# A change to a kernel

A Trainium2 kernel in Tile. Each change is traced through the code before it is run; then its result is given, and at the end why.

## The inputs

From the reference program:

~~~python
D_MODEL = 1024
BATCH = 1
SEQ = 1024
DEPTH = 1
DEC_BATCH = 1
DEC_SEQ = 32
PAST_LEN = 512
CHUNK = 64
MIX_WIDTH = D_MODEL
GLA_WIDTH = MIX_WIDTH // 2
GLA_HEADS = 4
GLA_DV = GLA_WIDTH // GLA_HEADS
GLA_DK = GLA_DV // 2
GLA_KEY_WIDTH = GLA_HEADS * GLA_DK
GLA_RANK = 16
GLA_GATE_TEMP = 16.0
GMLP_WIDTH = MIX_WIDTH - GLA_WIDTH
GMLP_GROUPS = 4
GMLP_GROUP_DIM = GMLP_WIDTH // GMLP_GROUPS
GMLP_CHUNK = 128
D_FF = 4 * D_MODEL
N_IN = 2 * GLA_KEY_WIDTH + 2 * GLA_WIDTH + GLA_RANK + 2 * GMLP_WIDTH
DN_ALPHA = (2 * DEPTH) ** 0.25
DN_BETA = (8 * DEPTH) ** -0.25
LN_EPS = 1e-5
RMS_EPS = 1e-6
kernel_name = "hybrid_gla_gmlp_streaming_encoder_step"
_first_inputs = setup_inputs
_narrow_inputs = setup_inputs
~~~

The reference program's inputs, by name, type and shape:

~~~text
x_prompt: float32 [1, 1024, 1024]
x_sample: float32 [1, 32, 1024]
state_gla: float32 [1, 1, 4, 64, 128]
c_prompt: float32 [1, 1024]
c_sample: float32 [1, 1024]
ln_in_g: float32 [1024]
ln_in_b: float32 [1024]
w_ada: float32 [1, 1024, 6144]
b_ada: float32 [1, 6144]
w_in: float32 [1, 1024, 2576]
w_gate2: float32 [1, 16, 256]
b_gate2: float32 [1, 256]
gla_norm_g: float32 [1, 128]
gmlp_ln_g: float32 [1, 512]
gmlp_ln_b: float32 [1, 512]
w_spatial: float32 [1, 4, 128, 128]
b_spatial: float32 [1, 4, 128]
w_o: float32 [1, 1024, 1024]
b_o: float32 [1, 1024]
ln1_g: float32 [1, 1024]
ln1_b: float32 [1, 1024]
w_up: float32 [1, 1024, 4096]
b_up: float32 [1, 4096]
w_down: float32 [1, 4096, 1024]
b_down: float32 [1, 1024]
ln2_g: float32 [1, 1024]
ln2_b: float32 [1, 1024]
~~~

## The kernel

This version passes the check below. Parts that the changes do not touch are left out, as marked.

~~~python
import math
from contextlib import ExitStack
import numpy as np
import concourse.bacc as _bacc
import concourse.bass as bass
import concourse.tile as tile
from concourse import mybir
from concourse.bass_utils import run_bass_kernel_spmd as _run
F32 = mybir.dt.float32
F32R = mybir.dt.float32r
U32 = mybir.dt.uint32
AF = mybir.ActivationFunctionType
# ... lines 13 to 16 left out
P = 128
D = 1024
T = 1056
KT = 8
ALPHA = 2.0 ** 0.25
LN_EPS = 1e-5
RMS_EPS = 1e-6
GCLAMP = -640.0
RSH = 2.0 ** -16
BLK = [(0, 384), (384, 384), (768, 288)]
WIN = [[(0, 128, 0), (128, 128, 0), (256, 128, 0)],
       [(0, 128, 0), (128, 128, 0), (256, 128, 0)],
       [(0, 128, 0), (128, 128, 0), (256, 32, 1)]]
SEG = [[(0, 384, 0)], [(0, 384, 0)], [(0, 256, 0), (256, 32, 1)]]
# ... lines 31 to 37 left out
U_Q, U_K, U_R, U_ZU, U_V, U_ZV, U_O, U_UP, U_DN, U_ADA = 0, 2, 4, 8, 12, 16, 20, 28, 60, 92
NU = 92 + 48
class Order:
    def __init__(self):
        self.now = 0.0
        self.streams = []
    def add(self, gen, prio):
        s = [prio, self.now, gen, None]
        self.streams.append(s)
        self.streams.sort(key=lambda x: x[0])
        return s
    def run(self, until):
        while until in self.streams:
            best = None
            for s in self.streams:
                if s[3] is not None and not s[3]():
                    continue
                if s[1] <= self.now:
                    best = s
                    break
                if best is None or s[1] < best[1]:
                    best = s
            assert best is not None, "no stream can go on"
            self.now = max(self.now, best[1])
            best[3] = None
            try:
                r = next(best[2])
            except StopIteration:
                self.streams.remove(best)
# ... lines 67 to 72 stand in the diff
def cost(n):
    return max(n / 2.4, 106.0) + 2.0
def build(tc, io):
    nc = tc.nc
    V, S, G, PE, DM = nc.vector, nc.scalar, nc.gpsimd, nc.tensor, nc.sync
    order = Order()
    ctx = ExitStack()
    with ctx:
        ctx.enter_context(tc.manual_schedule())
        cst = ctx.enter_context(tc.tile_pool(name="cst", bufs=1))
        actp = ctx.enter_context(tc.tile_pool(name="actp", bufs=1))
        dram = ctx.enter_context(tc.tile_pool(name="dram", bufs=1, space=DRAM))
# ... lines 85 to 90 stand in the diff
        DM.dma_start(pv, io["pv"])
        ident = cst.tile([P, P], F32, name="ident")
        DM.dma_start(ident, io["ident"])
        mhalf = cst.tile([P, 1], F32, name="mhalf")
        V.memset(mhalf, -0.5)
# ... lines 96 to 98 left out
        def colb(ap, w):
            return ap.rearrange("p (k o) -> p k o", o=1).to_broadcast([P, w, 2])
        def bc2(name, k=0, w=None):
            w = w or PV[name][1]
            return colb(col(name, k, w), w)
        def split(hl, st):
            S.copy(hl[:, 0], st)
            V.tensor_tensor(hl[:, 1], st, hl[:, 0].bitcast(F32), ALU.subtract)
        class Units:
            def __init__(self, us):
                self.us, self.raw, self.hl, self.i = us, [], [], 0
            def ahead(self, nl, ns):
                while len(self.raw) < min(nl, len(self.us)) or len(self.hl) < min(ns, len(self.us)):
                    if len(self.raw) - len(self.hl) < 2 and len(self.raw) < min(nl, len(self.us)):
                        st = wp.tile([P, 1024], F32, tag="wst", name="wst", bufs=2)
                        DM.dma_start(st, io["w"][self.us[len(self.raw)]])
                        self.raw.append(st)
                    else:
                        hl = wp.tile([P, 2, 1024], F32R, tag="whl", name="whl", bufs=3)
                        split(hl, self.raw[len(self.hl)])
                        self.hl.append(hl)
            def get(self, u, n=1):
                assert self.us[self.i] == u, (self.us[self.i], u)
                r0 = self.i
                self.i += n
                self.ahead(r0 + 5, r0 + 3)
                return self.hl[r0:self.i] if n > 1 else self.hl[r0]
# ... lines 126 to 130 left out
        def ada_half(pt, h, units):
            for k in range(KT):
                g = k % 4
                PE.matmul(pt[32 * g:32 * g + 32, 256 * h:256 * h + 256], sc[:, k],
                          units[k // 4][:, 256 * (k % 4):256 * (k % 4) + 256],
                          start=(k < 4), stop=(k >= 4), tile_position=(0, 32 * g))
        def ada_ev(pt, pool, bufs):
            ev = pool.tile([P, 512], F32, tag="ge", name="adaev", bufs=bufs)
            V.tensor_copy(ev, pt)
            return ev
        def ada_fin(ev, t0s):
            tp = mm()
            for t in range(4):
                PE.transpose(tp[:, 128 * t:128 * t + 128], ev[:, 128 * t:128 * t + 128], ident)
            tv = tp.rearrange("p (t g c) -> p t c g", t=4, g=4)
            for h, t0 in enumerate(t0s):
                dst = mod[:, t0:t0 + 2, :]
                V.tensor_reduce(dst, tv[:, 2 * h:2 * h + 2, 0:2, :], AX.X, ALU.add)
                V.tensor_tensor(dst, dst, bc2("b_ada", t0, 2), ALU.add)
        def modc(c, k=0, w=8):
            return mod[:, 8 * c + k:8 * c + k + w, :]
        def vec(name):
            return cst.tile([P, KT, 2], F32, name=name)
        def row_stats(src, n):
# ... lines 155 to 160 left out
            G.tensor_scalar(rs[:n], mv[:n, 1:2], LN_EPS, None, ALU.add)
            G.tensor_tensor(rs[:n], rs[:n], mhalf[:n], ALU.pow)
            nb = sm.tile([P, 1], F32, tag="nb", name="nb")
            V.tensor_scalar(nb[:n], mv[:n, 0:1], rs[:n], -1.0, ALU.mult, ALU.mult)
            return rs, nb
        def turn(tiles, b, k):
            pt = mm()
            for (off, n, _), t in zip(WIN[b], tiles):
                PE.transpose(pt[:, off:off + n], t[:n, 128 * k:128 * k + 128], ident[:n, :n])
# ... lines 170 to 178 stand in the diff
        def fm_mm(pt, hl, act, n, korder, done):
            ks = list(korder)
            for i, k in enumerate(ks):
                for j, (a, b_) in enumerate(PASS):
                    PE.matmul(pt[:, :n], hl[:, a, 128 * k:128 * k + 128], act[:, b_, k, :n],
                              start=(i == 0 and j == 0), stop=(i == 7 and j == 2))
                if i % 2 == 1:
                    if i == 7:
                        done(pt)
                    yield 6 * cost(n), 0
        def fm_tile(hl, act, n, done, korder=range(KT)):
            yield from fm_mm(mm(), hl, act, n, korder, done)
        def tm_part(pt, hls, act, off, n, width, ks):
            per = 1024 // width
            for k in ks:
                hl, kk = hls[k // per], k % per
                for j, (a, b_) in enumerate(PASS):
                    PE.matmul(pt[:n, :width], act[:, a, k, off:off + n],
                              hl[:, b_, width * kk:width * kk + width],
                              start=(k == 0 and j == 0), stop=(k == 7 and j == 2))
# ... lines 199 to 204 stand in the diff
                      + [U_K, U_Q, U_V, U_V + 1, U_K + 1, U_Q + 1, U_V + 2, U_V + 3]
                      + [U_O + m for m in range(8)] * 3 + [U_UP + m for m in range(4)])
        for g in range(7):
            main_units += [U_DN + 4 * g, U_UP + 4 * g + 4, U_DN + 4 * g + 1, U_UP + 4 * g + 5,
                           U_DN + 4 * g + 2, U_DN + 4 * g + 3, U_UP + 4 * g + 6, U_UP + 4 * g + 7]
        main_units += [U_DN + 28 + dp for dp in range(4)] * 3
        wu = Units(main_units)
# ... lines 212 to 236 stand in the diff
                    if not stage:
                        f = actp.tile([P, 2, 1024], F32, tag="fm0", name="st3")
                        stage.extend([f[:, 0], f[:, 1]])
# ... lines 240 to 408 stand in the diff
            DM.dma_start(wg2, io["w_g2"])
            DM.dma_start(msk, io["msk"])
            def consts_b():
                V.tensor_copy(wgr[:, :, 0:16], wgl)
                V.tensor_tensor(wgr[:, :, 16:32], wgl, wgr[:, :, 0:16].bitcast(F32), ALU.subtract)
                G.memset(ones, 1.0)
                G.memset(cb_[:, 0:1], 1.0)
                G.memset(cb_[:, 1:2], RMS_EPS * RSH)
                G.memset(cb_[:, 2:3], 0.5 * math.log(RSH))
                for t in att_t + cmp_t:
                    G.memset(t, 0.0)
            class Pair:
                def __init__(self, p):
                    self.p = p
                    self.q, self.k, self.v, self.b, self.dd = [], [], [], [], []
                    self.st = [pb.tile([P, 128], F32, name=f"st{p}{c}") for c in range(2)]
                    DM.dma_start(self.st[1], io["state"][128 * p:128 * p + 128])
                    self.elem = 0
                    self.out = 0
# ... lines 428 to 447 stand in the diff
                    pt = mm()
                    for k in range(KT):
# ... lines 450 to 456 stand in the diff
                hl = wu.get((U_Q if which == "q" else U_K) + pr.p)
                for b in range(3):
                    n = BLK[b][1]
                    if pr.p and b > 0:
                        yield lambda: prs[0].elem >= 3 * b
                    def done(pt):
                        t = pb.tile([P, 384], F32, tag=which, name=which, bufs=4)
                        if which == "q":
                            S.mul(t[:, :n], pt[:, :n], 0.125)
                        else:
                            S.copy(t[:, :n], pt[:, :n])
                        lst.append(t)
                    yield from fm_tile(hl, hT[b], n, done)
            def proj_v(pr):
                hls = wu.get(U_V + 2 * pr.p, 2)
                for b in range(3):
                    for wi, (off, n, c) in enumerate(WIN[b]):
                        if pr.p:
                            yield lambda: prs[0].out > 3 * b + wi
                        pt = mm()
                        for ks in ((0, 1, 2, 3), (4, 5, 6, 7)):
                            tm_part(pt, hls, hT[b], off, n, 256, ks)
                            if ks[0]:
                                t = pb.tile([P, 256], F32, tag="v", name="v", bufs=9)
                                S.copy(t[:n], pt[:n, :256])
                                pr.v.append(t)
                            yield 12 * cost(256), 0
            def gate(pr):
                p = pr.p
                for b in range(3):
# ... lines 487 to 493 stand in the diff
                    S.activation(e[:, :n], e[:, :n], AF.Exp, scale=-1.0)
                    S.activation(e[:, :n], e[:, :n], AF.Ln, bias=cb_[:, 0:1])
                    g = tmp384("g")
                    V.tensor_scalar(g[:, :n], pt[:, :n], bg, 0.0, ALU.add, ALU.min)
                    V.tensor_tensor(g[:, :n], g[:, :n], e[:, :n], ALU.subtract)
                    bb = pb.tile([P, 384], F32, tag="b", name="b", bufs=4)
                    for off, w, _ in WIN[b]:
                        V.tensor_tensor_scan(bb[:, off:off + w], ones[:, :w], g[:, off:off + w], 0.0, ALU.mult, ALU.add)
                    dd = pb.tile([P, 2, 384], F32, tag="dd", name="dd", bufs=2)
# ... lines 503 to 505 left out
                    G.tensor_tensor(dv[0][:, :, 1:2], gv[:, :, 1:2], gv[:, :, 1:2], ALU.subtract)
                    G.tensor_scalar(dv[0][:, :, 0:1], gv[:, :, 1:2], -1.0, None, ALU.mult)
                    G.tensor_scalar(dv[0][:, :, 2:3], gv[:, :, 2:3], 1.0, None, ALU.mult)
                    G.tensor_tensor(dv[0][:, :, 3:4], gv[:, :, 2:3], gv[:, :, 3:4], ALU.add)
                    G.tensor_scalar(dd[:, 1, :n], dd[:, 0, :n], -1.0, None, ALU.mult)
                    pr.b.append(bb)
                    pr.dd.append(dd)
                    yield 4 * cost(n), 0
            R16 = 1.0 / 16.0
            LV = (64, 32, 16, 8, 4)
            def elem(pr, b, wi):
                off, w, _ = WIN[b][wi]
# ... lines 518 to 550 left out
            def gram(pr, b, wi, zx):
                off, w, c = WIN[b][wi]
# ... lines 553 to 587 left out
            def outp(pr, b, wi, zx, ak, o):
                off, w, c = WIN[b][wi]
                z, x, el = zx
                att, ks = ak
                vt = pr.v[3 * b + wi]
                st = pr.st[c]
                first = (c == 0 and b == 0 and wi == 0)
                ds = mm()
                for hd in range(2):
                    PE.matmul(ds[64 * hd:64 * hd + 64, :128], ks[:w, 64 * hd:64 * hd + 64],
                              vt[:w, 128 * hd:128 * hd + 128], start=True, stop=True, tile_position=(0, 64 * hd))
                for hd in range(2):
                    ov = o[hd][:, off:off + w]
                    r = slice(64 * hd, 64 * hd + 64)
                    if not first:
                        PE.matmul(ov, st[r], x[r, 3, :w], start=True, stop=False, tile_position=(64 * hd, 0))
                    PE.matmul(ov, vt[:w, 128 * hd:128 * hd + 128], att[:w, hd, :w], start=first, stop=True)
                if first:
                    V.tensor_copy(st, ds[:, :128])
                else:
                    V.scalar_tensor_tensor(st, st, el, ds[:, :128], ALU.mult, ALU.add)
                if c == 1 or (b == 2 and wi == 1):
                    DM.dma_start(io["st_s" if c else "st_p"][128 * pr.p:128 * pr.p + 128], st)
                pr.out += 1
            def gla_norm(pr, b, obs):
# ... lines 613 to 619 stand in the diff
                for hd in range(2):
                    ob, sq = obs[hd], sqs[hd]
                    ms = mm()
                    PE.matmul(ms[:, :n], ones, sq[:, :n], start=True, stop=True)
# ... lines 624 to 630 stand in the diff
                pr.normed += 1
            def gla(pr):
                nxt = None
                for b in range(3):
                    o = [psb.tile([P, 512], F32, tag="o", name="o", bufs=2) for _ in range(2)]
                    for wi in range(3):
# ... lines 637 to 641 left out
                        w = WIN[b][wi][1]
                        ak = gram(pr, b, wi, zx)
                        j = 3 * b + wi + 1
# ... lines 645 to 649 left out
                        outp(pr, b, wi, zx, ak, o)
                        if wi == 2:
                            n = BLK[b][1]
# ... lines 653 to 661 left out
            def ada_stream():
                for i in range(8):
                    cb = (8, 10, 16, 18, 12, 14, 20, 22)[i]
                    pt = mm()
                    for h in range(2):
# ... lines 667 to 673 left out
                        if h == 1:
                            ev = ada_ev(pt, pb, 1)
# ... lines 676 to 682 left out
            def mod_vectors():
                V.tensor_scalar(G1, modc(2), 1.0, None, ALU.add)
                V.tensor_tensor(gb1, G1, bc2("b_o"), ALU.mult)
                V.scalar_tensor_tensor(a2, modc(4), 1.0, bc2("ln1_g"), ALU.add, ALU.mult)
                V.scalar_tensor_tensor(c2, modc(4), 1.0, bc2("ln1_b"), ALU.add, ALU.mult)
                V.tensor_tensor(c2, c2, modc(3), ALU.add)
                V.tensor_scalar(G2, modc(5), 1.0, None, ALU.add)
                V.tensor_tensor(c3, G2, bc2("b_down"), ALU.mult)
                V.scalar_tensor_tensor(c3, bc2("ln1_b"), ALPHA, c3, ALU.mult, ALU.add)
                V.tensor_scalar(ag1, col("ln1_g", 0, 8), ALPHA, None, ALU.mult)
            mhl, y = [None] * 3, [None] * 3
            KO = (4, 5, 6, 7, 0, 1, 2, 3)
            def mix_split(b):
                yield lambda: prs[1].normed > b
                t = actp.tile([P, 2, KT, BLK[b][1]], F32R, tag=f"act{b}", name=f"mhl{b}")
                for k in KO:
                    S.copy(t[:, 0, k], mix[b][:, k])
                    V.tensor_tensor(t[:, 1, k], mix[b][:, k], t[:, 0, k].bitcast(F32), ALU.subtract)
                    yield 0, 500
                mhl[b] = t
                y[b] = actp.tile([P, KT, BLK[b][1]], F32, tag=f"fm{b}", name=f"y{b}")
            def out_proj(b, pool):
                yield lambda: mhl[b] is not None
# ... lines 706 to 712 stand in the diff
                            S.activation(y[b][:, m, off:off + w], pt[:, off:off + w], AF.Identity,
                                         scale=G1[:, m, c:c + 1], bias=gb1[:, m, c:c + 1])
# ... lines 715 to 723 stand in the diff
                yield from proj_qk(prs[0], "k")
                yield from proj_qk(prs[0], "q")
                order.add(gla(prs[0]), 2)
                yield from proj_v(prs[0])
                yield from proj_qk(prs[1], "k")
                yield from proj_qk(prs[1], "q")
                order.add(gate(prs[1]), 1)
                g1 = order.add(gla(prs[1]), 3)
                yield from proj_v(prs[1])
                yield lambda: ada_done[0] == 8
                mod_vectors()
                for b in range(3):
                    order.add(mix_split(b), 4)
                yield from out_proj(0, pb)
                yield lambda: mhl[2] is not None
            m = order.add(main_b(), 6)
            order.add(ada_stream(), 5)
            order.run(m)
# ... lines 742 to 747 stand in the diff
                for hf in range(2):
                    pt = mm()
                    for kk in range(4):
                        PE.transpose(pt[:n, 128 * kk:128 * kk + 128], src[:, 4 * hf + kk, off:off + n], ident)
                    pts.append(pt)
                rs, nb = row_stats([pt[:n] for pt in pts], n)
                t = pd.tile([P, D], F32, tag="row", name="row", bufs=4)
                for hf in range(2):
                    S.activation(t[:n, 512 * hf:512 * hf + 512], pts[hf][:n], AF.Identity, scale=rs[:n], bias=nb[:n])
                return t
            def norm1(b):
                tl = []
                for off, n, _ in WIN[b]:
                    tl.append(to_rows(y[b], off, n))
                    yield 900, 3000
                yield 0, 2500
                h2b = actp.tile([P, 2, KT, BLK[b][1]], F32R, tag=f"act{b}", name=f"h2{b}")
                accb = actp.tile([P, KT, BLK[b][1]], F32, tag=f"fm{b}", name=f"acc{b}")
                for k in range(KT):
                    pt = turn(tl, b, k)
                    tmp = pd.tile([P, 384], F32, tag="tmp", name="t2", bufs=3)
                    split_affine(h2b, pt, k, b, a2, c2, tmp)
# ... lines 770 to 775 left out
            def up_tile(hl, m, f, b):
                s0, n = BLK[b]
                def done(pt):
                    t = pd.tile([P, 384], F32, tag="tmp", name="rl", bufs=3)
                    S.activation(t[:, :n], pt[:, :n], AF.Relu, bias=col("b_up", m))
                    V.tensor_tensor(t[:, :n], t[:, :n], t[:, :n], ALU.mult)
                    S.copy(f[:, 0, s0:s0 + n], t[:, :n])
                    V.tensor_tensor(f[:, 1, s0:s0 + n], t[:, :n], f[:, 0, s0:s0 + n].bitcast(F32), ALU.subtract)
# ... lines 784 to 787 left out
            def up(m, fs):
                hl = wu.get(U_UP + m)
# ... lines 790 to 793 left out
            def down(g, dp, fs, bs):
                hl = wu.get(U_DN + 4 * g + dp)
# ... lines 796 to 857 left out
def _units(i):
    w_in, w_o = _np(i["w_in"])[0], _np(i["w_o"])[0]
    w_up, w_dn, w_ada = _np(i["w_up"])[0], _np(i["w_down"])[0], _np(i["w_ada"])[0]
    def fm(w):
# ... lines 862 to 870 left out
    return np.ascontiguousarray(np.concatenate(parts, 0))
def _pv(i):
    cols = []
    for n, (_, w) in PV.items():
        a = _np(i[{"c_p": "c_prompt", "c_s": "c_sample"}.get(n, n)]).reshape(w, 128)
        cols.append(a.T)
    return np.ascontiguousarray(np.concatenate(cols, 1))
def _masks():
    j = np.arange(128)[:, None] % 32
    t = np.arange(32)[None, :]
    m = np.zeros((128, 4, 32), np.uint32)
# ... lines 882 to 885 left out
def kernel(**i):
    f = lambda a: np.ascontiguousarray(a)
    w_in = _np(i["w_in"])[0]
    wg2 = _np(i["w_gate2"])[0]
    ins = {
        "x": f(np.concatenate([_np(i["x_prompt"])[0], _np(i["x_sample"])[0]], 0)),
        "w": _units(i),
# ... lines 893 to 899 stand in the diff
        "wsT": f(_np(i["w_spatial"])[0].transpose(2, 0, 1)),
        "trilT": f(np.triu(np.ones((128, 128), np.float32))),
        "msk": _masks(),
        "state": f(_np(i["state_gla"]).reshape(256, 128)),
# ... lines 904 to 906 left out
    outs = {"y_p": (1024, D), "y_s": (32, D), "st_p": (256, 128), "st_s": (256, 128), "v_s": (32, 512)}
    nc = _bacc.Bacc("TRN2", target_bir_lowering=False, num_devices=1)
    io, arrays = {}, {}
    for n, a in ins.items():
        arrays[f"in_{n}_dram"] = a
        io[n] = nc.dram_tensor(f"in_{n}_dram", a.shape, mybir.dt.from_np(a.dtype), kind="ExternalInput").ap()
    for k, (n, s) in enumerate(outs.items()):
        io[n] = nc.dram_tensor(f"out_{k}_dram", s, F32, kind="ExternalOutput").ap()
    with tile.TileContext(nc) as tc:
        build(tc, io)
    r = _run(nc, [arrays], core_ids=[0])
    g = [r.results[0][f"out_{k}_dram"] for k in range(len(outs))]
    return (g[0].reshape(1, 1024, D), g[1].reshape(1, 32, D), g[2].reshape(1, 1, 4, 64, 128),
            g[3].reshape(1, 1, 4, 64, 128), g[4].reshape(1, 1, 32, 512))
~~~

## The check

Each version is built for the chip and then run in the instruction-level simulator with its race detector on. The run must end, and the outputs must be finite and agree with the reference within bounds. A version can fail by a data race, a semaphore race, a deadlock, NaN or inf, wrong values, a read of memory that it has not written, or a refusal by the build. The simulator fills memory that was never written with NaN and refuses most reads of bytes that still belong to an earlier tile. Tile gives a tile its slot at its first write; tiles of one tag take their slots in the order in which the code first writes them, while other ready work may be reordered; a deadlock over slots is found when the kernel is built. The race detector takes semaphore waits and drains, with what follows from them, as order. Queue order serves between TensorE's matmuls and transposes, except in the row-tile case below; on another engine it does not order a compute instruction's write after an earlier compute instruction's read, whatever the distance. It also counts as data races, when nothing orders them, two engines on one PSUM bank and 32-partition quadrant, reads included; two matmuls from different row tiles of one tiling mode into one bank and quadrant; and two Pool instructions in which different Q7 cores both read or both write the same 16 partitions, the cores being counted from each operand's start partition. A wait on an engine's compute instruction covers its earlier compute instructions. Most reads of SBUF or PSUM bytes last written under another tensor's name are refused, padding included.

## Change 1, to the kernel above

~~~diff
--- before.py
+++ after.py
@@ -67,6 +67,8 @@
                 continue
             if callable(r):
                 best[3] = r
+            elif isinstance(r, float):
+                best[1] = max(self.now, r)
             else:
                 self.now += r[0]
                 best[1] = self.now + r[1]
@@ -85,6 +87,7 @@
         sm = ctx.enter_context(tc.tile_pool(name="sm", bufs=4))
         wp = ctx.enter_context(tc.tile_pool(name="wp", bufs=1))
         cur = {}
+        bufs_of = {"t1": 2, "tmp": 2}
         def mm():
             return cur["ps"].tile([P, 512], F32, tag="mm", name="mm", bufs=cur["mm"])
         pv = cst.tile([P, NPV], F32, name="pv")
@@ -170,9 +173,11 @@
             return pt
         def split_affine(dst, pt, k, b, av, cv, tmp):
             for off, n, c in SEG[b]:
-                a_, c_ = av[:, k, c:c + 1], cv[:, k, c:c + 1]
-                S.activation(dst[:, 0, k, off:off + n], pt[:, off:off + n], AF.Identity, scale=a_, bias=c_)
-                V.tensor_scalar(tmp[:, off:off + n], pt[:, off:off + n], a_, c_, ALU.mult, ALU.add)
+                V.tensor_scalar(tmp[:, off:off + n], pt[:, off:off + n], av[:, k, c:c + 1], cv[:, k, c:c + 1],
+                                ALU.mult, ALU.add)
+            for off, n, c in SEG[b]:
+                S.activation(dst[:, 0, k, off:off + n], pt[:, off:off + n], AF.Identity,
+                             scale=av[:, k, c:c + 1], bias=cv[:, k, c:c + 1])
             n = BLK[b][1]
             G.tensor_tensor(dst[:, 1, k, :n], tmp[:, :n], dst[:, 0, k, :n].bitcast(F32), ALU.subtract)
         PASS = ((0, 0), (0, 1), (1, 0))
@@ -199,6 +204,19 @@
         hT = [actp.tile([P, 2, KT, BLK[b][1]], F32R, tag=f"act{b}", name=f"hT{b}") for b in range(3)]
         mix = [None] * 3
         base = dram.tile([KT, P, T], F32, name="base")
+        def proj_act(u0, ms, func, pool, tag):
+            for m in ms:
+                hl = wu.get(u0 + m)
+                for b in range(3):
+                    n = BLK[b][1]
+                    def done(pt):
+                        if func == AF.Gelu:
+                            ge = pool.tile([P, 384], F32, tag=tag, name="gu", bufs=bufs_of[tag])
+                            S.activation(ge[:, :n], pt[:, :n], func)
+                            V.tensor_tensor(mix[b][:, 4 + m], mix[b][:, 4 + m], ge[:, :n], ALU.mult)
+                        else:
+                            S.activation(mix[b][:, m], pt[:, :n], func)
+                    yield from fm_tile(hl, hT[b], n, done)
         a1, c1 = vec("a1"), vec("c1")
         ag, ab = cst.tile([P, KT], F32, name="ag"), cst.tile([P, KT], F32, name="ab")
         main_units = ([U_ZU + m for m in range(4)] + [U_R + m for m in range(4)]
@@ -212,25 +230,31 @@
         with tc.tile_pool(name="pa", bufs=1, reuse_waits="tile") as pa, \
                 tc.tile_pool(name="psa", bufs=1, space=PSUM, reuse_waits="tile") as psa:
             cur["ps"], cur["mm"] = psa, 8
-            xs = {}
-            def load_x(b, wi):
+            xs, at = {}, {}
+            sent = [0.0]
+            def loaded(key, nbytes):
+                sent[0] = max(sent[0], order.now) + nbytes / 290.0
+                at[key] = sent[0] + 3000.0
+            def load_x(b, wi, t):
                 off, n, _ = WIN[b][wi]
-                t = pa.tile([P, D], F32, tag="x", name="x", bufs=5)
                 s0 = BLK[b][0] + off
                 DM.dma_start(t[:n], io["x"][s0:s0 + n])
                 xs[b, wi] = t
+                loaded(("x", b, wi), n * 4096)
+            def x_tile():
+                return pa.tile([P, D], F32, tag="x", name="x", bufs=5)
             def norm_x(b, wi):
                 n, t = WIN[b][wi][1], xs[b, wi]
                 rs, nb = row_stats([t[:n, 0:512], t[:n, 512:1024]], n)
                 S.activation(t[:n], t[:n], AF.Identity, scale=rs[:n], bias=nb[:n])
-            stage = []
             f0 = actp.tile([P, 3, 1024], F32, tag="fm0", name="st0")
             f1 = actp.tile([P, 3, 1024], F32, tag="fm1", name="st1")
             f2 = actp.tile([P, 2, 1024], F32, tag="fm2", name="st2")
-            stage += [f0[:, i] for i in range(3)] + [f1[:, i] for i in range(3)] + [f2[:, i] for i in range(2)]
+            stage = [f0[:, i] for i in range(3)] + [f1[:, i] for i in range(3)] + [f2[:, i] for i in range(2)]
             for _ in range(3):
                 t = wp.tile([P, 2, 1024], F32, tag="whl", name="wst2", bufs=3)
                 stage += [t[:, 0], t[:, 1]]
+            ua, zraw, zvw = [], [], []
             def load_ada(kp):
                 r = []
                 for i, (cb, j) in enumerate(((4 + kp, 0), (4 + kp, 1), (kp, 0), (kp, 1))):
@@ -240,169 +264,170 @@
                     t = stage.pop(0)
                     DM.dma_start(t, io["w"][U_ADA + 2 * cb + j])
                     r.append(t)
-                return r
-            zraw = []
+                ua.append(r)
+                loaded(("ada", kp), 4 * 524288)
             def load_zv(i):
                 st = wp.tile([P, 1024], F32, tag="wst", name="wst", bufs=2)
                 DM.dma_start(st, io["w"][U_ZV + i])
                 zraw.append(st)
-            zvw = []
-            def split_zv(i):
-                hl = pa.tile([P, 2, 1024], F32R, tag="zvw", name="zvw", bufs=4)
-                split(hl, zraw[i])
-                zvw.append(hl)
+                loaded(("zv", i), 524288)
+            load_x(0, 0, x_tile())
+            load_ada(0)
+            load_x(0, 1, x_tile())
+            load_x(0, 2, x_tile())
+            load_zv(0)
+            load_ada(1)
+            load_zv(1)
+            load_x(1, 0, x_tile())
+            load_ada(2)
+            load_zv(2)
+            load_x(1, 1, x_tile())
+            load_ada(3)
+            load_zv(3)
+            wsT = pa.tile([P, 4, 128], F32, name="wsT")
+            DM.dma_start(wsT, io["wsT"])
+            tril = pa.tile([P, 128], F32, name="tril")
+            DM.dma_start(tril, io["trilT"])
+            gl_g = pa.tile([P, 512], F32, name="gl_g")
+            gl_b = pa.tile([P, 512], F32, name="gl_b")
+            DM.dma_start(gl_g, io["gmlp_g"].to_broadcast([P, 512]))
+            DM.dma_start(gl_b, io["gmlp_b"].to_broadcast([P, 512]))
+            bsp = pa.tile([P, 4, 128], F32, name="bsp")
+            DM.dma_start(bsp, io["b_sp"].to_broadcast([P, 512]).rearrange("p (g i) -> p g i", g=4))
+            loaded("consts", 10 * 131072)
+            def x_late():
+                yield lambda: adak[0] >= 3
+                for a_, b_ in (((1, 2), (2, 0)), ((2, 1), (2, 2))):
+                    t = wp.tile([P, 2, 1024], F32, tag="whl", name="xw", bufs=3)
+                    load_x(*a_, t[:, 0])
+                    load_x(*b_, t[:, 1])
             V.tensor_scalar(ag, col("ln_in_g", 0, 8), ALPHA, None, ALU.mult)
             V.tensor_scalar(ab, col("ln_in_b", 0, 8), ALPHA, None, ALU.mult)
-            def ada_first(kp, units):
-                pt = mm()
-                ada_half(pt, 0, units[0:2])
-                ada_half(pt, 1, units[2:4])
-                return ada_ev(pt, pa, 3)
-            def ada_first2(kp, ev):
-                ada_fin(ev, (8 + 2 * kp, 2 * kp))
-                k = 2 * kp
-                r = slice(k, k + 2)
-                V.scalar_tensor_tensor(a1[:, r], modc(1, k, 2), 1.0, bc2("ln_in_g", k, 2), ALU.add, ALU.mult)
-                V.scalar_tensor_tensor(c1[:, r], modc(1, k, 2), 1.0, bc2("ln_in_b", k, 2), ALU.add, ALU.mult)
-                V.tensor_tensor(c1[:, r], c1[:, r], modc(0, k, 2), ALU.add)
-            def to_h(b, k):
-                n_ = BLK[b][1]
-                pt = turn([xs[b, wi] for wi in range(3)], b, k)
-                tmp = pa.tile([P, 384], F32, tag="t1", name="t1", bufs=2)
-                split_affine(hT[b], pt, k, b, a1, c1, tmp)
-                bs = pa.tile([P, 384], F32, tag="bs", name="bs", bufs=2)
-                S.activation(bs[:, :n_], pt[:, :n_], AF.Identity, scale=ag[:, k:k + 1], bias=ab[:, k:k + 1])
-                DM.dma_start(base[k, :, BLK[b][0]:BLK[b][0] + n_], bs[:, :n_])
-            load_x(0, 0)
-            ua = [load_ada(0)]
-            load_x(0, 1)
-            load_x(0, 2)
-            load_zv(0)
-            ua.append(load_ada(1))
-            load_zv(1)
-            norm_x(0, 0)
-            evs = ada_first(0, ua[0])
-            norm_x(0, 1)
-            norm_x(0, 2)
-            split_zv(0)
-            ua.append(load_ada(2))
-            load_zv(2)
-            ada_first2(0, evs)
-            to_h(0, 0)
-            to_h(0, 1)
-            zp = [mm() for _ in range(3)]
-            for kp in range(4):
-                if kp < 3:
-                    evs = ada_first(kp + 1, ua[kp + 1])
-                    split_zv(kp + 1)
-                for wi in range(3):
-                    tm_part(zp[wi], zvw, hT[0], 128 * wi, 128, 512, (2 * kp,))
-                if kp < 3:
-                    ada_first2(kp + 1, evs)
-                    if kp == 0:
-                        ua.append(load_ada(3))
-                        load_zv(3)
-                        load_x(1, 0)
-                        load_x(1, 1)
-                        wsT = pa.tile([P, 4, 128], F32, name="wsT")
-                        DM.dma_start(wsT, io["wsT"])
-                        tril = pa.tile([P, 128], F32, name="tril")
-                        DM.dma_start(tril, io["trilT"])
-                        gl_g = pa.tile([P, 512], F32, name="gl_g")
-                        gl_b = pa.tile([P, 512], F32, name="gl_b")
-                        DM.dma_start(gl_g, io["gmlp_g"].to_broadcast([P, 512]))
-                        DM.dma_start(gl_b, io["gmlp_b"].to_broadcast([P, 512]))
-                        bsp = pa.tile([P, 4, 128], F32, name="bsp")
-                        DM.dma_start(bsp, io["b_sp"].to_broadcast([P, 512]).rearrange("p (g i) -> p g i", g=4))
-                for wi in range(3):
-                    tm_part(zp[wi], zvw, hT[0], 128 * wi, 128, 512, (2 * kp + 1,))
-                if kp < 3:
-                    to_h(0, 2 * kp + 2)
-                    to_h(0, 2 * kp + 3)
-            V.tensor_tensor(wsT, wsT, tril.rearrange("p (o i) -> p o i", o=1).to_broadcast([P, 4, 128]), ALU.mult)
-            mix[:] = [actp.tile([P, KT, BLK[b][1]], F32, tag=f"fm{b}", name=f"mix{b}") for b in range(3)]
+            adak, hk, xn = [0], [0, 0, 0], {}
+            def ada_first():
+                for kp in range(4):
+                    yield at["ada", kp]
+                    pt = mm()
+                    ada_half(pt, 0, ua[kp][0:2])
+                    ada_half(pt, 1, ua[kp][2:4])
+                    ev = ada_ev(pt, pa, 3)
+                    yield 2050, 900
+                    ada_fin(ev, (8 + 2 * kp, 2 * kp))
+                    k = 2 * kp
+                    r = slice(k, k + 2)
+                    V.scalar_tensor_tensor(a1[:, r], modc(1, k, 2), 1.0, bc2("ln_in_g", k, 2), ALU.add, ALU.mult)
+                    V.scalar_tensor_tensor(c1[:, r], modc(1, k, 2), 1.0, bc2("ln_in_b", k, 2), ALU.add, ALU.mult)
+                    V.tensor_tensor(c1[:, r], c1[:, r], modc(0, k, 2), ALU.add)
+                    yield 450, 0
+                    adak[0] = kp + 1
+            def x_rows():
+                for b in range(3):
+                    for wi in range(3):
+                        yield lambda: ("x", b, wi) in at
+                        yield at["x", b, wi]
+                        norm_x(b, wi)
+                        yield 0, 500
+                        xn[b, wi] = 1
+            def zv_split():
+                for i in range(4):
+                    yield at["zv", i]
+                    hl = pa.tile([P, 2, 1024], F32R, tag="zvw", name="zvw", bufs=4)
+                    split(hl, zraw[i])
+                    zvw.append(hl)
+                yield at["consts"]
+                V.tensor_tensor(wsT, wsT, tril.rearrange("p (o i) -> p o i", o=1).to_broadcast([P, 4, 128]), ALU.mult)
+            def to_h():
+                for b in range(3):
+                    yield lambda: all((b, wi) in xn for wi in range(3))
+                    n_ = BLK[b][1]
+                    if b:
+                        yield 0, 2500
+                    for k in range(KT):
+                        yield lambda: adak[0] > k // 2
+                        pt = turn([xs[b, wi] for wi in range(3)], b, k)
+                        tmp = pa.tile([P, 384], F32, tag="t1", name="t1", bufs=2)
+                        split_affine(hT[b], pt, k, b, a1, c1, tmp)
+                        bs = pa.tile([P, 384], F32, tag="bs", name="bs", bufs=2)
+                        S.activation(bs[:, :n_], pt[:, :n_], AF.Identity, scale=ag[:, k:k + 1], bias=ab[:, k:k + 1])
+                        DM.dma_start(base[k, :, BLK[b][0]:BLK[b][0] + n_], bs[:, :n_])
+                        yield 3 * 110, 900
+                        hk[b] = k + 1
+            mixed = [0]
+            def mix_tiles():
+                if not mixed[0]:
+                    mixed[0] = 1
+                    mix[:] = [actp.tile([P, KT, BLK[b][1]], F32, tag=f"fm{b}", name=f"mix{b}") for b in range(3)]
             def zv_rows(pt, b, off, n, c):
                 ge = pa.tile([P, 512], F32, tag="ge", name="ge", bufs=3)
                 S.activation(ge[:n], pt[:n], AF.Gelu)
                 rs, nb = row_stats([ge[:n]], n)
                 V.tensor_scalar(ge[:n], ge[:n], rs[:n], nb[:n], ALU.mult, ALU.add)
                 G.tensor_tensor(ge[:n], ge[:n], gl_g[:n], ALU.mult)
-                G.tensor_tensor(ge[:n], ge[:n], gl_b[:n], ALU.add)
+                V.tensor_tensor(ge[:n], ge[:n], gl_b[:n], ALU.add)
                 if c:
                     DM.dma_start(io["v_s"], ge[:n])
                 return ge
             def zv_mix(ge, b, off, n):
+                mix_tiles()
                 sp = mm()
                 for g in range(4):
                     PE.matmul(sp[:, 128 * g:128 * g + n], ge[:n, 128 * g:128 * g + 128], wsT[:n, g, :n],
                               start=True, stop=True)
                 V.tensor_tensor(mix[b][:, 4:8, off:off + n],
                                 sp.rearrange("p (g i) -> p g i", g=4)[:, :, :n], bsp[:, :, :n], ALU.add)
-            xdone = {}
-            spat, started = [0], [0]
+            spat = [0]
             def zv_tail(pt, b, wi):
                 off, n, c = WIN[b][wi]
-                yield lambda: started[0] - spat[0] < 3
-                started[0] += 1
                 ge = zv_rows(pt, b, off, n, c)
                 yield 0, 7000
                 zv_mix(ge, b, off, n)
+                yield 900, 0
                 spat[0] += 1
-                yield 900, 0
-            nzv = [0]
             def zv_main():
-                for wi in range(3):
-                    nzv[0] += 1
-                    order.add(zv_tail(zp[wi], 0, wi), 1)
+                zp = [mm() for _ in range(3)]
+                for k in range(KT):
+                    yield lambda: hk[0] > k and len(zvw) > k // 2
+                    if k % 2 == 0:
+                        yield 0, 1000
+                    for wi in range(3):
+                        tm_part(zp[wi], zvw, hT[0], 128 * wi, 128, 512, (k,))
+                        if k == 7:
+                            order.add(zv_tail(zp[wi], 0, wi), 1)
+                        yield 3 * cost(512), 0
                 for b in (1, 2):
                     for wi, (off, n, c) in enumerate(WIN[b]):
-                        yield lambda: xdone.get(b) and nzv[0] - spat[0] < 2
                         pt = mm()
                         for k in range(0, KT, 2):
+                            yield lambda: hk[b] > k + 1
                             tm_part(pt, zvw, hT[b], off, n, 512, (k, k + 1))
                             if k == 6:
-                                nzv[0] += 1
                                 order.add(zv_tail(pt, b, wi), 1)
                             yield 6 * cost(512), 0
+                yield lambda: spat[0] >= 7
+                yield from proj_act(U_ZU, (0,), AF.Gelu, pa, "t1")
                 yield lambda: spat[0] == 9
-            def x_stream():
-                norm_x(1, 0)
-                norm_x(1, 1)
-                load_x(1, 2)
-                load_x(2, 0)
-                load_x(2, 1)
-                yield 0, 3000
-                norm_x(1, 2)
-                yield 0, 3500
-                for k in range(KT):
-                    to_h(1, k)
-                    yield 3 * 115, 600
-                xdone[1] = 1
-                load_x(2, 2)
-                norm_x(2, 0)
-                yield 0, 3000
-                norm_x(2, 1)
-                yield 0, 3000
-                norm_x(2, 2)
-                yield 0, 4000
-                for k in range(KT):
-                    to_h(2, k)
-                    yield 3 * 115, 700
-                xdone[2] = 1
+            def prefetch():
+                yield lambda: hk[2] == 8
                 wu.ahead(2, 2)
             m = order.add(zv_main(), 5)
-            order.add(x_stream(), 0)
+            order.add(x_rows(), -2)
+            order.add(ada_first(), -1)
+            order.add(x_late(), -1)
+            order.add(zv_split(), 0)
+            order.add(to_h(), 2)
+            order.add(prefetch(), 3)
             order.run(m)
+            mix_tiles()
         with tc.tile_pool(name="pb", bufs=1, reuse_waits="tile") as pb, \
                 tc.tile_pool(name="psb", bufs=1, space=PSUM, reuse_waits="tile") as psb:
             cur["ps"], cur["mm"] = psb, 4
             wgl = pb.tile([P, KT, 16], F32, name="wgl")
-            wg2 = pb.tile([32, 256], F32, name="wg2")
+            wg2 = pb.tile([96, 256], F32, name="wg2")
             wgr = pb.tile([P, KT, 32], F32R, name="wgr")
             msk = pb.tile([P, 4, 32], U32, name="msk")
             ones = pb.tile([P, P], F32, name="ones")
             cb_ = pb.tile([P, 3], F32, name="cb")
-            glr = [pb.tile([32, BLK[b][1]], F32, name=f"glr{b}") for b in range(3)]
+            glr = pb.tile([96, 384], F32, name="glr")
             att_t = [pb.tile([P, 2, 128], F32, name=f"att{i}") for i in range(2)]
             cmp_t = [pb.tile([P, 2, 32], F32, name=f"cmp{i}") for i in range(2)]
             DM.dma_start(wgl, io["w_glr"])
@@ -428,20 +453,7 @@
                     self.normed = 0
             prs = [Pair(0), Pair(1)]
             def tmp384(name):
-                return pb.tile([P, 384], F32, tag="tmp", name=name, bufs=3)
-            def proj_act(u0, func):
-                for m in range(4):
-                    hl = wu.get(u0 + m)
-                    for b in range(3):
-                        n = BLK[b][1]
-                        def done(pt):
-                            if func == AF.Gelu:
-                                ge = tmp384("ge")
-                                S.activation(ge[:, :n], pt[:, :n], func)
-                                V.tensor_tensor(mix[b][:, 4 + m], mix[b][:, 4 + m], ge[:, :n], ALU.mult)
-                            else:
-                                S.activation(mix[b][:, m], pt[:, :n], func)
-                        yield from fm_tile(hl, hT[b], n, done)
+                return pb.tile([P, 384], F32, tag="tmp", name=name, bufs=2)
             def proj_glr():
                 for b in range(3):
                     n = BLK[b][1]
@@ -450,7 +462,7 @@
                         for j in range(2):
                             PE.matmul(pt[:32, :n], wgr[:, k], hT[b][:, j, k, :n], start=(k == 0 and j == 0),
                                       stop=(k == 7 and j == 1))
-                    V.tensor_copy(glr[b], pt[:32, :n])
+                    V.tensor_copy(glr[32 * b:32 * b + 32, :n], pt[:32, :n])
                     yield 16 * cost(n), 0
             def proj_qk(pr, which):
                 lst = getattr(pr, which)
@@ -487,7 +499,9 @@
                     n = BLK[b][1]
                     yield lambda: prs[0].elem + prs[1].elem >= 3 * (3 * p + b - 1)
                     pt = mm()
-                    PE.matmul(pt[:, :n], wg2[:, 128 * p:128 * p + 128], glr[b], start=True, stop=True)
+                    r = slice(32 * b, 32 * b + 32)
+                    PE.matmul(pt[:, :n], wg2[r, 128 * p:128 * p + 128], glr[r, :n], start=True, stop=True,
+                              tile_position=(32 * b, 0))
                     e = tmp384("e")
                     bg = col("b_gate2", p)
                     S.activation(e[:, :n], pt[:, :n], AF.Abs, bias=bg)
@@ -613,7 +627,7 @@
                 n = BLK[b][1]
                 sqs = []
                 for hd in range(2):
-                    sq = tmp384("sq")
+                    sq = pb.tile([P, 384], F32, tag="sq", name="sq", bufs=3)
                     S.activation(sq[:, :n], obs[hd][:, :n], AF.Square)
                     sqs.append(sq)
                 yield 0, 1500
@@ -624,7 +638,12 @@
                     S.activation(sq[:, :n], ms[:, :n], AF.Ln, scale=RSH / 128, bias=cb_[:, 1:2])
                     S.activation(sq[:, :n], sq[:, :n], AF.Exp, scale=-0.5, bias=cb_[:, 2:3])
                     mx = mix[b][:, 2 * pr.p + hd]
+                    nw = pb.tile([P, 384], F32, tag="sq", name="nw", bufs=3)
+                    V.scalar_tensor_tensor(nw[:, :n], ms[:, :n], 128 * RMS_EPS, sq[:, :n], ALU.add, ALU.mult)
+                    V.tensor_tensor(nw[:, :n], nw[:, :n], sq[:, :n], ALU.mult)
                     G.tensor_tensor(mx, mx, sq[:, :n], ALU.mult)
+                    V.tensor_scalar(nw[:, :n], nw[:, :n], -0.5 / 128, 1.5, ALU.mult, ALU.add)
+                    G.tensor_tensor(mx, mx, nw[:, :n], ALU.mult)
                     V.scalar_tensor_tensor(mx, ob[:, :n], col("gla_norm_g", 0), mx, ALU.mult, ALU.mult)
                     yield 4 * cost(n), 0
                 yield 0, 2000
@@ -706,7 +725,7 @@
                 s0, n = BLK[b]
                 for m in range(KT):
                     hl = wu.get(U_O + m)
-                    bt = pool.tile([P, 384], F32, tag="tmp", name="bt", bufs=3)
+                    bt = pool.tile([P, 384], F32, tag="tmp", name="bt", bufs=bufs_of["tmp"])
                     DM.dma_start(bt[:, :n], base[m, :, s0:s0 + n])
                     def done(pt):
                         for off, w, c in SEG[b]:
@@ -715,9 +734,9 @@
                         G.tensor_tensor(y[b][:, m], y[b][:, m], bt[:, :n], ALU.add)
                     yield from fm_tile(hl, mhl[b], n, done, KO)
             def main_b():
-                yield from proj_act(U_ZU, AF.Gelu)
+                yield from proj_act(U_ZU, (1, 2, 3), AF.Gelu, pb, "tmp")
                 consts_b()
-                yield from proj_act(U_R, AF.Silu)
+                yield from proj_act(U_R, range(4), AF.Silu, pb, "tmp")
                 S.preload_act_table_set("natural_log_exp_and_others")
                 yield from proj_glr()
                 order.add(gate(prs[0]), 1)
@@ -742,6 +761,7 @@
         with tc.tile_pool(name="pd", bufs=1, reuse_waits="tile") as pd, \
                 tc.tile_pool(name="psd", bufs=1, space=PSUM, reuse_waits="tile") as psd:
             cur["ps"], cur["mm"] = psd, 8
+            bufs_of["tmp"] = 3
             h2, acc = [None] * 3, [None] * 3
             def to_rows(src, off, n):
                 pts = []
@@ -893,7 +913,7 @@
         "pv": _pv(i),
         "ident": np.eye(128, dtype=np.float32),
         "w_glr": f(w_in[:, 1536:1552].reshape(8, 128, 16).transpose(1, 0, 2)),
-        "w_g2": f(np.concatenate([wg2, wg2], 0)),
+        "w_g2": f(np.concatenate([wg2] * 6, 0)),
         "gmlp_g": f(_np(i["gmlp_ln_g"])),
         "gmlp_b": f(_np(i["gmlp_ln_b"])),
         "b_sp": f(_np(i["b_spatial"]).reshape(1, 512)),
~~~

### Trace

1. Hunks in order.
   - `Order.run` accepts floats as absolute times.
   - `bufs_of` is new.
   - `split_affine` does the V work before the S work.
   - `proj_act` is hoisted and takes a pool and tag.
   - Phase A issues all early loads up front. The streams `ada_first`, `x_rows`, `zv_split`, `to_h`, `zv_main`, `x_late` and `prefetch` replace the fixed order. The guards on `started` and `nzv` go, and the `gl_b` add moves to V.
   - `glr` becomes one [96,384] tile, `wg2` is [96,256], and the gate matmul has a row tile.
   - Pool tag `tmp` goes from 3 to 2, and `sq` is new with 3.
   - `gla_norm` gains a correction through `nw`.
   - `bt` takes `bufs_of`, `main_b` takes m 1..3, and the host repeats `wg2` six times.

2. Do the up-front loads close a cycle over slots? `load_zv(2)` and `load_zv(3)` reuse `wst` (bufs=2) before `split` of zraw[0] and zraw[1] is in the code. The stage list has 8+6=14 halves for 16 units, so `load_ada(3)` takes `st3` in tag `fm0`, before `ada_half` of kp 0 reads `st0`. The SP order is x00, ada0, x01, x02, zv0, ada1, zv1, x10, ada2, zv2, x11, ada3, zv3, consts. The forward waits are zv2 on split 0, ada3 on the kp 0 matmuls, and zv3 on split 1.

3. The planned times follow from `nbytes / 290` plus 3000: x00 4808, ada0 12039, x01 13847, x02 15655, zv0 17463, ada1 24694, zv1 26502, x10 28310, ada2 35541, x11 39157, ada3 46388, zv3 48196, consts 52716. The kp 0 matmuls need only ada0. Split 0 is issued near 17715, with x00..x02 and kp 0 before it, all loaded ahead of zv2.

4. The `bs` ring (2) is the harder part: its stores to `base` queue on SP behind every preload. `to_h` k=0 and k=1 use both slots near 16.2k and 17.4k. Bs for k=2 waits for the first store, which sits behind zv3, which waits for split 1. If split 1 came after k=2 on S, that would be a cycle. `ada_first` kp 1 runs at 24694, `yield 2050, 900` moves now to 26744, and its second half is ready at 27644. `zv_split` is ready at 26502, so split 1 is issued at 26744, before adak reaches 2. The S order is therefore split 1, then bs 2. No cycle, provided other ready work goes on while the DMA waits for its slot, as the stated slot rule has it.

5. `x_late` waits for `adak[0] >= 3`. Its two `xw` tiles take the slots of the first two `wst2` tiles, whose reads are the kp 2 matmuls, already issued. The x22 half holds 32 rows and `norm_x` and `turn` read `[:n]`. The five `x_tile()` calls match bufs=5. `prefetch` waits for hk[2]==8, so every transpose of `xw` precedes the `whl` splits.

6. With the `started` guard gone, can a fourth `ge` (bufs=3) block S while the matmul of the first is behind it on PE? Tails 0..2 start near 54k, and their mixes are due 7000 later, near 61-63k. Block 1 loads give x12 at 54524, so `to_h(1)` starts no earlier than 57.5k and hk[1]=8 comes no earlier than 67.3k; tail 3 starts after that. Later tails are at least 4*1292=5168 apart against a 7000 delay, so at most two overlap. The `adaev` copies in this tag are read by 50k. The ring holds.

7. `proj_act(U_ZU, (0,))` starts at `spat >= 7`, yet block 2 needs windows 7 and 8 of mix[2]. Let E be the end of the zv matmuls. Tail 7 mixes near E+1832 and tail 8 near E+7000. Blocks 0 and 1 cost 4*972 each, so block 2 begins no earlier than E+7776 and its `done` comes 3*732 later, no earlier than E+9972. Both windows are written first in code order, and a dependency follows. `wsT` is masked after 52716, ahead of the first mix near 61k. The `mix` tiles are first written, into the `fm` slots, after all ada reads.

8. PSUM `mm` has 8 slots in phase A: three `zp` stay open across the block 0 chain and the others are short-lived, leaving five. `zp` is first written at k=0, when `hk[0] > 0` and a split exist. Between the pools, all tails finish through `spat[0] == 9`.

9. `glr[32*b:32*b+32, :n]` is written by V from `pt[:32, :n]`: 32 partitions moved to start 0, 32 or 64. The matmul reads `wg2[r]` and `glr[r, :n]` from the same start, and `tile_position=(32*b, 0)` agrees with it, as the Trainium skill on TensorE asks. Six copies of the 16-row `wg2` give 96 rows, each block the old pair. Each gate has its own bank, and a reused bank was first read by S and V, so no two row tiles meet in it.

10. The sq ring: sq0, sq1, nw0, nw1 over 3 slots. nw1 takes sq0's slot, whose last readers (V, V and G in hd=0) are issued before. Another pair's norm between would stall S on its own later Ln. Both pairs' `o` tiles share two slots (bufs=2), held from a block's first window until S has copied them for the norm, so the other pair likely has not finished its windows then.

11. The correction: sq is r, `(ms + 128*eps)*r*r` is 128*m*r², and the scale gives 1.5-0.5*m*r², one Newton step. Each V op has at most one PSUM input, and the G ops read only SBUF.

12. `tmp` at 2: the gate's e and g fill it inside one step. `bt` is held across yields in `out_proj(0, pb)`, but gate b=2 of pair 1 opens at elem sum 12, before pair 1's first norm, so no gate runs then. Any tmp uses inside the left-out `elem` lines cannot be checked. In `pd`, `bufs_of` returns to 3.

13. Space in pb: +4608 (sq) -1536 (tmp) -2688 (glr) = +384 bytes. The total cannot be formed from the printed lines. Phase A adds no tags.

14. `split_affine` still writes tmp and dst over every SEG before G subtracts. S and V on one bank are serialized by the bank tracking. The `gl_b` add on V follows G through a tile dependency.

15. Forecast: no printed line leads to a fault. The riskiest new accesses are the DMAs of zv3 and `st3` issued ahead of the readers of their slots, with the `base` stores behind them. For zv3, what closes them is that split 1, planned at 26502, goes on S before the third `bs`, which waits until adak reaches 2; `st3` waits only on the kp 0 matmuls. What remains is how the builder takes such early loads, and any unseen tmp users.

Verdict before the run: it passes the check (chance of passing: 70 in 100).

### Result

The version passed the check.

## Why change 1 passed

A near version deadlocked:

~~~text
DeadlockException: Deadlock detected!
Tile wst_4867 (needed by I-4868, InstDMACopy from kernel.py::117) is waiting for a slot of tag 'wst' (without tag= or offset=, a tile's tag is its name) of pool 'wp' (bufs=2); all of that tag's slots are held by wst_4701, wst_4706.
Tile nw_4799 (needed by I-4800, InstTensorScalarPtr from kernel.py::640) is waiting for a slot of tag 'tmp' of pool 'pb' (bufs=3); all of that tag's slots are held by bt_4708, sq_4735, sq_4737.
[cut]
~~~

From that version to this one (the hunks that bear on the fault; 5 others are left out):

~~~diff
--- before.py
+++ after.py
@@ -88,5 +88,5 @@
         wp = ctx.enter_context(tc.tile_pool(name="wp", bufs=1))
         cur = {}
-        bufs_of = {"t1": 2, "tmp": 3}
+        bufs_of = {"t1": 2, "tmp": 2}
         def mm():
             return cur["ps"].tile([P, 512], F32, tag="mm", name="mm", bufs=cur["mm"])
@@ -454,5 +454,5 @@
             prs = [Pair(0), Pair(1)]
             def tmp384(name):
-                return pb.tile([P, 384], F32, tag="tmp", name=name, bufs=3)
+                return pb.tile([P, 384], F32, tag="tmp", name=name, bufs=2)
             def proj_glr():
                 for b in range(3):
@@ -626,5 +628,5 @@
                 sqs = []
                 for hd in range(2):
-                    sq = tmp384("sq")
+                    sq = pb.tile([P, 384], F32, tag="sq", name="sq", bufs=3)
                     S.activation(sq[:, :n], obs[hd][:, :n], AF.Square)
                     sqs.append(sq)
@@ -637,5 +639,5 @@
                     S.activation(sq[:, :n], sq[:, :n], AF.Exp, scale=-0.5, bias=cb_[:, 2:3])
                     mx = mix[b][:, 2 * pr.p + hd]
-                    nw = tmp384("nw")
+                    nw = pb.tile([P, 384], F32, tag="sq", name="nw", bufs=3)
                     V.scalar_tensor_tensor(nw[:, :n], ms[:, :n], 128 * RMS_EPS, sq[:, :n], ALU.add, ALU.mult)
                     V.tensor_tensor(nw[:, :n], nw[:, :n], sq[:, :n], ALU.mult)
@@ -724,5 +726,5 @@
                 for m in range(KT):
                     hl = wu.get(U_O + m)
-                    bt = pool.tile([P, 384], F32, tag="tmp", name="bt", bufs=3)
+                    bt = pool.tile([P, 384], F32, tag="tmp", name="bt", bufs=bufs_of["tmp"])
                     DM.dma_start(bt[:, :n], base[m, :, s0:s0 + n])
                     def done(pt):
~~~

The tightest place is `gla_norm` running while `out_proj(0, pb)` is open. `bt` is loaded first and read only in `done`, by `G.tensor_tensor(y[b][:, m], y[b][:, m], bt[:, :n], ALU.add)`, several yields later. A norm can come in between.

In the near version `sq`, `nw` and `bt` all used tag `tmp` with three slots. The message shows `nw_4799` waiting while `bt_4708`, `sq_4735` and `sq_4737` hold them. The V write of `nw` needs a slot. The `sq` tiles have readers behind that write. The release of `bt` likely stands on G behind `G.tensor_tensor(mx, mx, nw[:, :n], ALU.mult)`, which needs `nw`. The `wst_4867` load likely waits downstream, on splits queued behind the blocked V.

Here `nw = pb.tile([P, 384], F32, tag="sq", name="nw", bufs=3)` shares only with `sq`. The first `nw` takes the third slot. The second takes the first `sq`'s slot, whose last readers are already issued. An open `bt` in `tmp` no longer counts. The rule, from the task text and the message, is that a slot must be freed by work not queued behind its waiter. The older kernel had no `nw`, so three slots were enough for this crossing.

The trace in hindsight. The forecast was right. Step 10 decided most: it counted two `sq` and two `nw` tiles over three slots and found the readers that free the first. Step 12 covered `bt` against the gate only; the crossing of `bt` with the norm, where the near version stopped, was never posed. Step 15 named the early loads as the riskiest place, and the near run broke elsewhere. The load times recount to within 2 (ada3 comes to 46389, zv3 to 48197), and the 5168 spacing, the bound E+9972 and the 384 bytes recount exactly. Steps 10 and 12 lean on left-out lines of `gla` and `elem`. The result settles the doubts about early loads, unseen `tmp` users and space, for the build and simulator; a chip run is not run.

To carry over. When a temporary is added to a helper that interleaves with another stream, list every tile of its tag that the other stream can hold open across a yield, and check that the tag still has a slot to spare for the new tile, or that one is freed by work not queued behind the new tile's first write or its readers.
